# A change to a kernel

A Trainium2 kernel in Tile. Each change is traced through the code before it is run; then its result is given, and at the end why.

## The inputs

From the reference program:

~~~python
D_MODEL = 2048
BATCH = 1
SEQ = 256
DEPTH = 2
DEC_BATCH = 8
DEC_SEQ = 8
PAST_LEN = 256
PAGE_SIZE = 128
N_MIXERS = 2
N_A_LAYERS = (DEPTH + N_MIXERS - 1) // N_MIXERS
N_B_LAYERS = DEPTH // N_MIXERS
CHUNK = 128
A_WIDTH = D_MODEL
A_GROUPS = 16
A_GROUP_DIM = A_WIDTH // A_GROUPS
N_HEADS = 16
HEAD_DIM = D_MODEL // N_HEADS
N_KV_HEADS = 4
Q_PER_KV = N_HEADS // N_KV_HEADS
IDX_HEADS = 16
IDX_DIM = 64
TOPK_MAX = 256
Q_BLOCK = 128
ROPE_THETA = 10000.0
IDX_W_SCALE = (IDX_HEADS * IDX_DIM) ** -0.5
B_Q = N_HEADS * HEAD_DIM
B_KV = N_KV_HEADS * HEAD_DIM
B_IQ = IDX_HEADS * IDX_DIM
B_PROJ = B_Q + 2 * B_KV + B_IQ + IDX_DIM + IDX_HEADS
B_SPLITS = [B_Q, B_Q + B_KV, B_Q + 2 * B_KV, B_Q + 2 * B_KV + B_IQ, B_Q + 2 * B_KV + B_IQ + IDX_DIM]
D_FF = 5632
CONV_WIDTH = 3
EPS = 1e-6
kernel_name = "hybrid_chunkgmlp_dsa_convffn_step"
~~~

The reference program's inputs, by name, type and shape:

~~~text
x_prompt: float32 [1, 256, 2048]
x_sample: float32 [8, 8, 2048]
cache_k: float32 [1, 20, 128, 4, 128]
cache_v: float32 [1, 20, 128, 4, 128]
cache_idx_k: float32 [1, 20, 128, 64]
state_ffn_conv: float32 [2, 8, 2, 11264]
page_table: int32 [8, 2]
a_norm: float32 [1, 2048]
a_w_in: float32 [1, 2048, 4096]
a_v_norm: float32 [1, 2048]
a_w_s: float32 [1, 16, 128, 128]
a_b_s: float32 [1, 16, 128]
a_w_out: float32 [1, 2048, 2048]
b_norm: float32 [1, 2048]
b_w_in: float32 [1, 2048, 4176]
b_q_norm: float32 [1, 128]
b_k_norm: float32 [1, 128]
b_w_o: float32 [1, 2048, 2048]
f_norm: float32 [2, 2048]
f_w_in: float32 [2, 2048, 11264]
f_conv_w: float32 [2, 3, 11264]
f_conv_b: float32 [2, 11264]
f_w_out: float32 [2, 5632, 2048]
~~~

## The kernel

This version passes the check below. Parts that the changes do not touch are left out, as marked.

~~~python
from contextlib import ExitStack
import concourse.bass as bass
import concourse.tile as tile
from concourse import mybir
from concourse._compat import with_exitstack
F32 = mybir.dt.float32
F32R = mybir.dt.float32r
I32 = mybir.dt.int32
AF = mybir.ActivationFunctionType
ALU = mybir.AluOpType
PSUM = bass.MemoryType.PSUM
D = 2048
NK = 16
NT = 320
SEQ = 256
NS = 64
FF = 5632
NFF = 44
EPS = 1e-6
REPL = -3.3e38
FILL = -3.0e38
NEG = -1.0e30
SCALE = 128 ** -0.5
IDXW = (16 * 64) ** -0.5
TOKW = (128, 128, 64)
MAGIC = float(0x5F3759DF)
SLOT = 0.82
BACKLOG = 3.0
AHEAD = 0.3
SLACK = 0.9
STEPS = 2
LATENCY = 0.1
PE = -1
class Task:
    def __init__(self, gen, wake, urgent, t):
        self.gen, self.wake, self.first, self.pe, self.t = gen, wake, urgent, not urgent, t
class Side:
    def __init__(self):
        self.slot = 0
        self.clock = 0.0
        self.tasks = []
        self.flags = set()
        self.load = {}
        self.cur = None
        self.banks = [0.0, 0.0]
    def side_bank(self):
        if self.banks[0] < 1e9:
            self.clock = max(self.clock, self.banks[0])
        self.banks.pop(0)
        self.banks.append(1e9)
    def add(self, gen, delay=0, urgent=False):
        self.tasks.append(Task(gen, self.slot + delay, urgent, self.cur.t if self.cur else 0.0))
    def op(self, key, t):
        c = self.cur
        if key == "pe":
            if c is None:
                return
            self.clock = max(self.clock, c.t) + t
            c.t = self.clock
            return
        free = max(self.load.get(key, 0.0), self.clock)
        if key == "dma":
            self.load[key] = free + t
            if c:
                c.t = max(c.t, free + t + 2.2)
            return
        end = max(free, c.t + LATENCY if c else 0.0) + t
        self.load[key] = end
        if c:
            c.t = end
    def full(self):
        return any(self.load.get(k, 0.0) - self.clock > BACKLOG for k in ("dve", "act"))
    def ready(self, it):
        if self.full():
            return False
        if it.pe:
            return max(it.t, self.banks[0]) <= self.clock - SLACK
        return it.t <= max(self.clock, min(self.load.get(k, 0.0) for k in ("dve", "act"))) + AHEAD
    def pump(self, force=False):
        self.slot += 1
        self.clock += SLOT
        cur, self.tasks = self.tasks, []
        keep = []
        steps = 0
        for it in cur:
            if it.wake <= self.slot and (force or it.first or (self.ready(it) and not (it.pe and steps >= STEPS))):
                self.cur = it
                steps += it.pe
                try:
                    d = next(it.gen)
                    it.wake = self.slot + max(d, 1)
                    it.first = it.first and d == 0
                    it.pe = d == PE
                    keep.append(it)
                except StopIteration:
                    pass
                self.cur = None
                self.banks = [min(b, it.t) for b in self.banks]
            else:
                keep.append(it)
        self.tasks = keep + self.tasks
    def ensure(self, flag):
        n = 0
        while flag not in self.flags:
            self.pump(n > 40)
            n += 1
            assert n < 5000, flag
    def set(self, flag):
        self.flags.add(flag)
class Engine:
    def __init__(self, engine, side, key, price):
        self.engine, self.side, self.key, self.price = engine, side, key, price
    def __getattr__(self, name):
        f = getattr(self.engine, name)
        if name == "value_load":
            return f
        def call(*a, **k):
            out = k["out"] if "out" in k else a[0]
            n = 1
            for d in out.shape[1:]:
                n *= d
            self.side.op(self.key, self.price(name, n))
            return f(*a, **k)
        return call
def pe_price(name, n):
    return max(n * 0.83, 107) * (1 if name == "transpose" else 2) / 1e3
def dve_price(name, n):
    return (n * (0.6 if name in ("tensor_copy", "tensor_scalar", "memset") else 1.04) + 90) / 1e3
def act_price(name, n):
    return (n * 0.83 + 230) / 1e3
def pool_price(name, n):
    return (n * 1.0 + 150) / 1e3
def dma_price(name, n):
    return max(0.55, n * 512 / 360e3)
@with_exitstack
def trunk(ctx: ExitStack, tc: tile.TileContext, i, o):
    nc = tc.nc
    S = Side()
# ... lines 139 to 141 left out
    dve = Engine(nc.vector, S, "dve", dve_price)
    act = Engine(nc.scalar, S, "act", act_price)
    fix = ctx.enter_context(tc.tile_pool(name="fix", bufs=1))
    rawp = ctx.enter_context(tc.tile_pool(name="rawp", bufs=3))
    splp = ctx.enter_context(tc.tile_pool(name="splp", bufs=3))
    mmp = ctx.enter_context(tc.tile_pool(name="mmp", bufs=6, space=PSUM))
    sdp = ctx.enter_context(tc.tile_pool(name="sdp", bufs=2, space=PSUM))
    xT = fix.tile([128, NK, NT], F32, name="xT")
    hh = fix.tile([128, NK, NT], F32R, name="hh")
    hl = fix.tile([128, NK, NT], F32R, name="hl")
    rh, rl, scr = [], [], []
    shared = ExitStack()
    def ring_pool():
        shared.close()
        pool_ = shared.enter_context(tc.tile_pool(name="ring", bufs=1))
        rh[:] = [pool_.tile([128, 4, NT], F32R, name=f"rh{b}") for b in range(3)]
        rl[:] = [pool_.tile([128, 4, NT], F32R, name=f"rl{b}") for b in range(3)]
    def scratch_pool():
        shared.close()
        pool_ = shared.enter_context(tc.tile_pool(name="scratch", bufs=1))
        scr[:] = [pool_.tile([128, 7680], F32, name="scr")]
    AW = 17880
    arena = fix.tile([128, AW], F32, name="arena")
    class Carve:
        def __init__(self, off):
            self.off = off
        def __call__(self, *shape):
            n = 1
            for s in shape:
                n *= s
            a = arena[:, self.off:self.off + n]
            self.off += n
            assert self.off <= AW, self.off
            if len(shape) == 2:
                return a.rearrange("p (a b) -> p a b", b=shape[1])
            if len(shape) == 3:
                return a.rearrange("p (a b c) -> p a b c", b=shape[1], c=shape[2])
            return a
    com = Carve(0)
    ident = com(128)
    ones = com(128)
    gT = com(80)
    sqr = [com(NT) for _ in range(2)]
    acc = com(NT)
    rs = com(NT)
    dg = com(3, 128)
    sm_v, sm_y, sm_t = com(12), com(12), com(12)
    base = com.off
    def wait(flag):
        while flag not in S.flags:
            yield 0
    free = {}
    def take(key, n=1):
        f = free.setdefault(key, list(range(n)))
        while not f:
            yield 0
        return f.pop(0)
    def give(key, b):
        free[key].append(b)
    bank = {}
    def evd(ps):
        S.set(("ev", bank[id(ps)]))
    def sd():
        S.side_bank()
        return sdp.tile([128, 512], F32, name="sd")
    def copy_act(out, in_):
        act.activation(out, in_, AF.Copy)
    def rsqrt(v, y, t):
        dve.tensor_scalar(t.bitcast(I32), v.bitcast(I32), 1, None, op0=ALU.arith_shift_right)
        dve.tensor_scalar(y.bitcast(I32), t.bitcast(I32), -1.0, MAGIC, op0=ALU.mult, op1=ALU.add)
        for _ in range(3):
            dve.tensor_tensor(t, y, y, op=ALU.mult)
            dve.scalar_tensor_tensor(t, t, -0.5, v, op0=ALU.mult, op1=ALU.mult)
            dve.scalar_tensor_tensor(y, t, 1.5, y, op0=ALU.add, op1=ALU.mult)
    def tok_rstd(a, n):
        ps = sd()
        for tt in range(3):
            w = TOKW[tt]
            pe.matmul(ps[0:w, tt:tt + 1], lhsT=a[:, tt * 128:tt * 128 + w], rhs=ones[:, 0:1], start=True, stop=True)
        v = sm_v[:, 0:3]
        dve.tensor_scalar(v[:, 0:2], ps[:, 0:2], 1.0 / n, EPS, op0=ALU.mult, op1=ALU.add)
        dve.tensor_scalar(v[0:64, 2:3], ps[0:64, 2:3], 1.0 / n, EPS, op0=ALU.mult, op1=ALU.add)
        rsqrt(v, sm_y[:, 0:3], sm_t[:, 0:3])
        return sm_y[:, 0:3]
    cnt = {}
    def square_acc(key, src, a):
        k = cnt.get(key, 0)
        cnt[key] = k + 1
        if k == 0:
            act.activation(a, src, AF.Square)
            return None
        b = yield from take("sq", 2)
        act.activation(sqr[b], src, AF.Square)
        return b
    def add_acc(a, b, eng=None):
        if b is not None:
            (eng or dve).tensor_tensor(a, a, sqr[b], op=ALU.add)
            give("sq", b)
    def norm_fin(st):
        r = tok_rstd(acc, D)
        for tt in range(3):
            w = TOKW[tt]
            dve.tensor_scalar(dg[0:w, tt, 0:w], ident[0:w, 0:w], r[0:w, tt:tt + 1], None, op0=ALU.mult)
        yield PE
        ps = sd()
        for tt in range(3):
            w = TOKW[tt]
            pe.matmul(ps[:, tt * 128:tt * 128 + w], lhsT=ones[0:w, :], rhs=dg[0:w, tt, 0:w], start=True, stop=True)
        dve.tensor_copy(rs, ps[:, 0:NT])
        S.set(("rs", st))
    def norm_tile(st, f, src, wait=1):
        g = gT[:, st * 16 + f:st * 16 + f + 1]
        act.activation(hh[:, f], src, AF.Copy, scale=g)
        q = yield from square_acc(("n", st), src, acc)
        yield wait
        dve.scalar_tensor_tensor(hl[:, f], src, g, hh[:, f].bitcast(F32), op0=ALU.mult, op1=ALU.subtract)
        add_acc(acc, q, pool if st == 0 else None)
        S.set(("h", st, f))
        cnt["h", st] = cnt.get(("h", st), 0) + 1
        if cnt["h", st] == NK:
            S.add(norm_fin(st), 2)
    def resid(ps, f, nxt):
        dve.tensor_tensor(xT[:, f], ps[:, 0:NT], xT[:, f], op=ALU.add)
        evd(ps)
        if nxt is None:
            return
        yield 1
        if nxt < 4:
            yield from norm_tile(nxt, f, xT[:, f])
        else:
            yield from final(f)
    groups = []
    def group(w, k0, nk, c0, ncols, rhs, done, start=None):
        groups.append(dict(w=w, k0=k0, nk=nk, c0=c0, nc=ncols, rhs=rhs, done=done, start=start))
    def rhs_x(st):
        def f(kt):
            S.ensure(("h", st, kt))
            return hh[:, kt], hl[:, kt]
        return f
    def rhs_ring(key, blks):
        def f(kt):
            S.ensure((key, kt))
            b = blks[kt // 4]
            return rh[b][:, kt % 4], rl[b][:, kt % 4]
        return f
    def split_in(blk, j, lo=0, hi=NT):
        return rh[blk][:, j, lo:hi], rl[blk][:, j, lo:hi]
    ca = Carve(base)
    v_tok = ca(3, D)
    wsT = ca(16, 128)
    wsS = ca(16, 64)
    gbc = ca(512)
    cvo = ca(512)
    ws8 = cvo[:, 0:128].rearrange("p (g t) -> p g t", t=8)
    m8x8 = cvo[:, 128:192].rearrange("p (b t) -> p b t", t=8)
    bs_flat = ca(2048)
    bs = bs_flat.rearrange("p (g t) -> p g t", t=128)
    acc2 = ca(NT)
    zt = [ca(NT) for _ in range(3)]
    vt = [ca(NT) for _ in range(3)]
    sb = [ca(NT) for _ in range(2)]
    inn = [ca(NT) for _ in range(2)]
    def x_load(f, n):
        sp.dma_start(xT[:, f:f + n], i["xT"][:, f:f + n])
        for k in range(f, f + n):
            x_time[k] = S.load["dma"] + 2.2
    x_time = {}
    def x_tile(f):
        g = gT[:, f:f + 1]
        if f > 3:
            S.cur.t = x_time[f]
            yield 1
        act.activation(hh[:, f], xT[:, f], AF.Copy, scale=g)
        dve.scalar_tensor_tensor(hl[:, f], xT[:, f], g, hh[:, f].bitcast(F32), op0=ALU.mult, op1=ALU.subtract)
        S.set(("h", 0, f))
        yield 1
        q = yield from square_acc(("n", 0), xT[:, f], acc)
        yield 1
        add_acc(acc, q, pool)
        cnt["h", 0] = cnt.get(("h", 0), 0) + 1
        if cnt["h", 0] == NK:
            S.add(norm_fin(0), 2)
    def ws_prep():
        yield from wait(("rs", 0))
        sp.dma_start(wsT, i["a_w_sT"])
        sp.dma_start(bs_flat, i["a_b_s"].rearrange("g t -> (g t)").partition_broadcast(128))
        sp.dma_start(ws8[0:64], i["a_w_s8"])
        sp.dma_start(m8x8[0:64], i["c_m8"])
        yield 1
        pool.affine_select(out=wsT, in_=wsT, pattern=[[0, 16], [1, 128]], compare_op=ALU.is_ge, fill=0.0,
                           base=0, channel_multiplier=-1)
        for b in range(8):
            dve.tensor_tensor(wsS[0:64, :, 8 * b:8 * b + 8], ws8[0:64], m8x8[0:64, b:b + 1, :].to_broadcast([64, 16, 8]),
                              op=ALU.mult)
        yield 1
        S.set("ws")
    def v_tile(f, ps):
        yield from wait(("rs", 0))
        b = yield from take("az", 3)
        z, v = zt[b], vt[b]
        dve.tensor_tensor(z, ps[:, 0:NT], rs, op=ALU.mult)
        evd(ps)
        yield 1
        act.activation(v, z, AF.Gelu_apprx_tanh)
        q = yield from square_acc("v", v, acc2)
        yield PE
        add_acc(acc2, q)
        p2 = sd()
        for tt in range(3):
            w = TOKW[tt]
            pe.transpose(p2[0:w, tt * 128:(tt + 1) * 128], v[:, tt * 128:tt * 128 + w], ident)
        copy_act(v_tok[:, 0:2, f * 128:(f + 1) * 128], p2[:, 0:256].rearrange("p (a b) -> p a b", b=128))
        copy_act(v_tok[0:64, 2, f * 128:(f + 1) * 128], p2[0:64, 256:384])
        give("az", b)
        cnt["vd"] = cnt.get("vd", 0) + 1
        if cnt["vd"] == 16:
            S.add(v_norm(), 2)
    def v_norm():
        r = tok_rstd(acc2, D)
        yield 1
        for tt in range(3):
            w = TOKW[tt]
            for hf in range(2):
                a = v_tok[0:w, tt, hf * 1024:(hf + 1) * 1024]
                dve.tensor_scalar(a, a, r[0:w, tt:tt + 1], None, op0=ALU.mult)
            yield 1
        S.set("vtok")
        for k in range(4):
            c = slice(512 * k, 512 * k + 512)
            sp.dma_start(gbc[0:64], i["a_v_norm"][0, c].partition_broadcast(64))
            yield 1
            dve.tensor_tensor(cvo[0:64], v_tok[0:64, 2, c], gbc[0:64], op=ALU.mult)
            yield 1
            sp.dma_start(o["new_chunk_v_sample"][:, c], cvo[0:64])
            yield 1
        S.set("cv")
    def u_tile(f, ps):
        yield from wait("vtok")
        yield from wait("ws")
        b = yield from take("az", 3)
        e = yield from take("as", 2)
        z, u, s, n = zt[b], vt[b], sb[e], inn[e]
        gv = gT[:, 64 + f:65 + f]
        dve.tensor_tensor(z, ps[:, 0:NT], rs, op=ALU.mult)
        evd(ps)
        p2 = sd()
        for cch in range(2):
            pe.matmul(p2[:, cch * 128:(cch + 1) * 128], lhsT=v_tok[:, cch, f * 128:(f + 1) * 128], rhs=wsT[:, f, :],
                      start=True, stop=True)
        pe.matmul(p2[:, 256:320], lhsT=v_tok[0:64, 2, f * 128:(f + 1) * 128], rhs=wsS[0:64, f, :], start=True, stop=True)
        yield 1
        act.activation(u, z, AF.Gelu_apprx_tanh)
        dve.scalar_tensor_tensor(s[:, 0:256].rearrange("p (c t) -> p c t", t=128),
                                 p2[:, 0:256].rearrange("p (c t) -> p c t", t=128), gv,
                                 bs[:, f:f + 1, :].to_broadcast([128, 2, 128]), op0=ALU.mult, op1=ALU.add)
        dve.scalar_tensor_tensor(s[:, 256:320].rearrange("p (b t) -> p b t", t=8),
                                 p2[:, 256:320].rearrange("p (b t) -> p b t", t=8), gv,
                                 bs[:, f:f + 1, 0:8].to_broadcast([128, 8, 8]), op0=ALU.mult, op1=ALU.add)
        yield 1
        dve.tensor_tensor(n, u, s, op=ALU.mult)
        h, l = split_in(f // 4 % 3, f % 4)
        act.activation(h, n, AF.Copy)
        yield 1
        dve.tensor_tensor(l, n, h.bitcast(F32), op=ALU.subtract)
        give("az", b)
        give("as", e)
        S.set(("us", f))
    def a_start():
        S.add(ws_prep(), 2)
    for q in range(4):
        group(i["a_w_in"], 0, 16, 2048 + 512 * q, 512, rhs_x(0), lambda c, ps, q=q: v_tile(4 * q + c, ps),
              start=a_start if q == 0 else None)
    def a_up(q):
        group(i["a_w_in"], 0, 16, 512 * q, 512, rhs_x(0), lambda c, ps: u_tile(4 * q + c, ps))
    def a_down(k0, nk):
        def rhs(kt):
            f = k0 + kt
            S.ensure(("us", f))
            return rh[f // 4 % 3][:, f % 4], rl[f // 4 % 3][:, f % 4]
        for q in range(4):
            group(i["a_w_out"], k0, nk, 512 * q, 512, rhs,
                  lambda c, ps, q=q: resid(ps, 4 * q + c, 1 if k0 + nk == 16 else None))
    for q in range(3):
        a_up(q)
    a_down(0, 8)
    a_up(3)
    a_down(8, 4)
    a_down(12, 4)
# ... lines 430 to 437 left out
    def f_prep(l):
        sp.dma_start(cwT, i["f_convT"][l])
        sp.dma_start(stT, i["stateT"][l])
        for a in aext:
            dve.memset(a, 0.0)
        yield 1
        S.set(("fprep", l))
    def conv_out(l):
        sp.dma_start(o["new_convT"][l], coll)
        yield 1
        S.set(("convout", l))
    def ff_tile(l, t, c, ps, blk):
        yield from wait(("rs", 1 + 2 * l))
        yield from wait(("fprep", l))
        a, cv = aext[c], cb[c]
        if ("ft", l, c) in cnt:
            yield from wait(("ft", l, cnt["ft", l, c]))
        cnt["ft", l, c] = t
        pool.tensor_copy(a[:, 258:338].rearrange("p (b t) -> p b t", t=10)[:, :, 0:2],
                         stT[:, :, t].rearrange("p (b j) -> p b j", j=2))
        dve.tensor_tensor(a[:, 2:258], ps[:, 0:256], rs[:, 0:256], op=ALU.mult)
        dve.tensor_tensor(a[:, 258:338].rearrange("p (b t) -> p b t", t=10)[:, :, 2:10],
                          ps[:, 256:320].rearrange("p (b t) -> p b t", t=8),
                          rs[:, 256:320].rearrange("p (b t) -> p b t", t=8), op=ALU.mult)
        evd(ps)
        yield 1
        act.activation(cv, a[:, 2:338], AF.Identity, scale=cwT[:, 2, t:t + 1], bias=cwT[:, 3, t:t + 1])
        pool.tensor_copy(coll[:, :, t].rearrange("p (s j) -> p s j", j=2),
                         a[:, 256:346].rearrange("p (s t) -> p s t", t=10)[:, :, 0:2])
# ... lines 467 to 470 left out
        if t < NFF:
            act.activation(sg[c], cv, AF.Silu)
            S.set(("ft", l, t))
            return
        t -= NFF
        b = yield from take("fin", 3)
        n = fin[b]
        dve.tensor_tensor(n[:, 0:256], sg[c][:, 0:256], cv[:, 0:256], op=ALU.mult)
# ... lines 479 to 483 left out
        h, lo = split_in(blk, c)
        act.activation(h, n, AF.Copy)
        yield 1
        dve.tensor_tensor(lo, n, h.bitcast(F32), op=ALU.subtract)
        give("fin", b)
        S.set((("ff", l), t))
        cnt["ff", l] = cnt.get(("ff", l), 0) + 1
        if cnt["ff", l] == NFF:
            S.add(conv_out(l), 2)
    def final(f):
        sp.dma_start(o["yT"][:, f], xT[:, f])
        yield 1
    def f_start(l):
        if l == 0:
            S.ensure("cv")
        S.add(f_prep(l), 3)
    def b_start():
        S.ensure(("convout", 0))
        scratch_pool()
        S.add(b_prep(), 1)
    def ffn(l):
        st = 1 + 2 * l
        chunks = ((0, 1), (2, 3, 4), (5, 6, 7), (8, 9, 10))
        def up(q, half, n):
            group(i["f_w_in"][l], 0, 16, FF * half + 512 * q, 512, rhs_x(st),
                  lambda c, ps: ff_tile(l, NFF * half + 4 * q + c, c, ps, n),
                  start=(lambda: f_start(l)) if q == 0 and half == 0 else None)
        def down(ch):
            def rhs(kt):
                S.ensure((("ff", l), 4 * ch[0] + kt))
                return rh[kt // 4][:, kt % 4], rl[kt // 4][:, kt % 4]
            nxt = (2 + 2 * l) if ch[-1] == 10 else None
            for q in range(4):
                group(i["f_w_out"][l], 4 * ch[0], 4 * len(ch), 512 * q, 512, rhs,
                      lambda c, ps, q=q: resid(ps, 4 * q + c, nxt))
        prev = None
        for ch in chunks:
            for n, q in enumerate(ch):
                up(q, 0, n)
                if n == 0 and prev:
# ... lines 524 to 530 left out
    V = cB(3, 512)
    MM = cB(384)
# ... lines 533 to 544 left out
    qS = [cB(2, 128) for _ in range(2)]
    phase = cB.off
    cI = Carve(phase)
    ikT = cI(NT)
# ... lines 549 to 560 left out
    m8, m8s = cI(8), cI(8)
    def scratch(off, b, n):
        a = scr[0][:, off:off + b * n]
        return a.rearrange("p (a b) -> p a b", b=b) if n > 1 else a
    iqT = lambda k: scratch(1024 * k, 256, 4)
    iqS = lambda: scratch(2048, 64, 8)
    rlu = lambda: scratch(3584, 512, 2)
    ikcT = lambda k: scratch(4608 + 512 * k, 512, 1)
    cA = Carve(phase)
    KTs = [cA(1024) for _ in range(2)]
    Vr = cA(8, 128)
    Sx = [cA(384) for _ in range(3)]
    PT = [cA(384) for _ in range(3)]
# ... lines 574 to 577 left out
    def fold(g):
        sp.dma_start(rC, i["c_rope"][:, :, 0:128])
        sp.dma_start(rS, i["c_rope"][:, :, 128:256])
        sp.dma_start(gq, g.partition_broadcast(128))
        yield 1
        dve.tensor_tensor(rC, rC, gq[:, None, :].to_broadcast([128, 3, 128]), op=ALU.mult)
        for a, b in ((0, 64), (64, 0)):
            dve.tensor_tensor(rS[:, :, a:a + 64], rS[:, :, a:a + 64], gq[:, None, b:b + 64].to_broadcast([128, 3, 64]),
                              op=ALU.mult)
# ... lines 587 to 599 left out
    def rope(src, y, p, n, half, C, Sn):
        d = 2 * half
        sv = src.rearrange("p (h d) -> p h d", d=d)
        yv = y[0:p, 0:n * d].rearrange("p (h d) -> p h d", d=d)
        tv = t2[0:p, 0:n * d].rearrange("p (h d) -> p h d", d=d)
        dve.tensor_tensor(tv[:, :, 0:half], sv[:, :, half:d], Sn[:, None, 0:half].to_broadcast([p, n, half]), op=ALU.mult)
        dve.tensor_tensor(tv[:, :, half:d], sv[:, :, 0:half], Sn[:, None, half:d].to_broadcast([p, n, half]), op=ALU.mult)
        dve.tensor_tensor(yv, sv, C[:, None, :].to_broadcast([p, n, d]), op=ALU.mult)
        dve.tensor_tensor(yv, yv, tv, op=ALU.add)
    def to_tok(tt):
        w = TOKW[tt]
        ps = sd()
        for c in range(4):
            pe.transpose(ps[0:w, c * 128:(c + 1) * 128], tB[c][:, tt * 128:tt * 128 + w], ident)
        return ps
    def to_feat(y, tt):
        w = TOKW[tt]
        ps = sd()
        for c in range(4):
            pe.transpose(ps[:, c * 128:c * 128 + w], y[0:w, c * 128:(c + 1) * 128], ident[0:w, 0:w])
        return ps
    def b_tile(kind, gi, c, ps):
        yield from wait(("rs", 2))
        if c == 0:
            yield from take("tB")
# ... lines 625 to 649 left out
        for tt in range(3):
# ... lines 651 to 671 left out
    def v_group(gi):
        yield from take("tok")
        for tt in range(3):
            w = TOKW[tt]
            ps = to_tok(tt)
            if tt == 2:
                give("tB", 0)
            copy_act(V[0:w, tt], ps[0:w, :])
            yield 1
            sp.dma_start(o["new_v_sample"] if tt == 2 else o["new_v_prompt"][tt * 128:(tt + 1) * 128], V[0:w, tt])
        give("tok", 0)
        S.set("v")
    def qk_group(gi):
        isk = gi < 0
        yield from wait("gk" if isk else "gq")
        if gi > 1:
            yield from wait((("o", gi - 2), 0))
# ... lines 689 to 694 left out
        for tt in range(3):
# ... lines 696 to 728 left out
    def ik_tile(c, ps):
        yield from wait(("rs", 2))
        yield from wait("bprep")
        z = ikT
# ... lines 733 to 735 left out
        p2 = sd()
        for tt in range(3):
# ... lines 738 to 741 left out
        for tt in range(3):
# ... lines 743 to 748 left out
        p2 = sd()
        for tt in range(3):
# ... lines 751 to 754 left out
        p2 = sd()
# ... lines 756 to 759 left out
        p2 = sd()
# ... lines 761 to 766 left out
    def topk(w, m, rounds, rest):
        for r in range(rounds):
            dve.max(out=m, in_=w)
            dve.match_replace(out=w, in_to_replace=m, in_values=w, imm_value=REPL)
            if r % 2:
                yield 1
        if rest:
            dve.max(out=m, in_=w)
            dve.memset(m[:, rest:8], REPL)
            dve.match_replace(out=w, in_to_replace=m, in_values=w, imm_value=REPL)
    def index_prompt():
        yield from wait("ik")
        first = {0: True, 1: True}
        def accum(q, h, src):
            d = sc[:, 0:128] if q == 0 else sc[:, 128:384]
            base_ = d
            if first[q]:
                base_ = CM[:, 128:256] if q == 0 else CM
                first[q] = False
            dve.scalar_tensor_tensor(d, src, iw[:, q, h:h + 1], base_, op0=ALU.mult, op1=ALU.add)
# ... lines 787 to 807 left out
    def index_cache():
        for pr in range(4):
            for j in range(4):
                src = i["cache_ikT"][bass.ds(pages[4 * pr + j], 1)].rearrange("a d t -> (a d) t")
                sp.dma_start(ikcT(pr)[:, j * 128:(j + 1) * 128], src)
            yield 1
        S.set("ikc")
# ... lines 815 to 846 left out
    def index_done():
        yield from wait("mm")
        yield from wait("sm")
        ring_pool()
        S.set("idx")
        for gi in range(4):
            for hf in range(2):
                S.add(attn_sample(gi, hf), 1)
# ... lines 855 to 860 left out
        ps = sd()
# ... lines 862 to 875 left out
        ps = sd()
# ... lines 877 to 881 left out
        ps = sd()
# ... lines 883 to 890 left out
    def done_o(gi):
        cnt["o", gi] = cnt.get(("o", gi), 0) + 1
        if cnt["o", gi] == 6:
            for j in range(4):
                S.set((("o", gi), j))
    def attn_sample(gi, hf):
        vc = slice(gi * 128, gi * 128 + 128)
        kb = yield from take("KT", 2)
        KT = KTs[kb]
        for j in range(8):
            sp.dma_start(KT[:, j * 128:(j + 1) * 128], i["cache_kT"][bass.ds(pages[8 * hf + j], 1), vc, :].rearrange("a d t -> (a d) t"))
        yield from take("Vr")
        t = S.cur.t
        for j in range(8):
            sp.dma_start(Vr[:, j], i["cache_v"][bass.ds(pages[8 * hf + j], 1), :, vc].rearrange("a p d -> (a p) d"))
        tv, S.cur.t = S.cur.t, t
        yield from wait(("q", gi))
        b = yield from take("attn", 3)
        yield PE
        s, pt, m, n, e = Sx[b][:, 0:NT], PT[b], mx[b][:, 0:1], nb[b][:, 0:1], sme[b][:, 0:1]
        q = qS[gi % 2][:, hf]
        ps = sd()
        for c in range(4):
            pe.matmul(ps[32 * c:32 * c + 32, 0:256], lhsT=q[:, 32 * c:32 * c + 32], rhs=KT[:, c * 256:(c + 1) * 256],
                      start=True, stop=True)
        pe.matmul(ps[:, 256:320], lhsT=q, rhs=kT[:, gi, 256:320], start=True, stop=True)
        give("KT", kb)
        dve.tensor_tensor_reduce(out=s, in0=ps[:, 0:NT], in1=Mrep[:, hf], scale=1.0, scalar=FILL, op0=ALU.add, op1=ALU.max,
                                 accum_out=m)
        dve.tensor_scalar(n, m, -SCALE, None, op0=ALU.mult)
        yield 1
        act.activation(s, s, AF.Exp, bias=n, scale=SCALE, accum_out=e)
        yield 1
        dve.reciprocal(e, e)
        dve.tensor_scalar(s, s, e, None, op0=ALU.mult)
        yield PE
        ps = sd()
        pe.transpose(ps[:, 0:128], s[:, 0:128], ident)
        pe.transpose(ps[:, 128:256], s[:, 128:256], ident)
        pe.transpose(ps[0:64, 256:384], s[:, 256:320], ident)
        copy_act(pt[:, 0:256], ps[:, 0:256])
        copy_act(pt[0:64, 256:384], ps[0:64, 256:384])
        S.cur.t = max(S.cur.t, tv)
        yield PE
        yield from wait("v")
        ps = sd()
        pe.matmul(ps[:, 0:128], lhsT=V[0:64, 2, vc], rhs=pt[0:64, 256:384], start=True, stop=False)
        for c in range(4):
            for pg in range(2):
                pe.matmul(ps[:, 32 * c:32 * c + 32], lhsT=Vr[:, 2 * c + pg], rhs=pt[:, pg * 128 + 32 * c:pg * 128 + 32 * c + 32],
                          start=False, stop=(c == 3 and pg == 1))
        give("Vr", 0)
        pv = ps[:, 0:128].rearrange("p (b g t) -> p g b t", g=4, t=8)
        h = rh[gi % 3][:, :, 256 + 32 * hf:288 + 32 * hf].rearrange("p g (b t) -> p g b t", t=8)
        l = rl[gi % 3][:, :, 256 + 32 * hf:288 + 32 * hf].rearrange("p g (b t) -> p g b t", t=8)
        act.activation(h, pv, AF.Copy)
        dve.tensor_tensor(l, pv, h.bitcast(F32), op=ALU.subtract)
        give("attn", b)
        done_o(gi)
    W = i["b_w_in"]
    group(W, 0, 16, 3072, 512, rhs_x(2), lambda c, ps: b_tile("iq", 0, c, ps), start=b_start)
    group(W, 0, 16, 4048, 128, rhs_x(2), ik_tile)
    group(W, 0, 16, 3584, 512, rhs_x(2), lambda c, ps: b_tile("iq", 1, c, ps))
    group(W, 0, 16, 2048, 512, rhs_x(2), lambda c, ps: b_tile("k", -1, c, ps))
    group(W, 0, 16, 2560, 512, rhs_x(2), lambda c, ps: b_tile("v", 0, c, ps))
    def qg(gi):
        group(W, 0, 16, 512 * gi, 512, rhs_x(2), lambda c, ps: b_tile("q", gi, c, ps))
    def og(gi):
        for q in range(4):
            group(i["b_w_o"], 4 * gi, 4, 512 * q, 512, rhs_ring(("o", gi), (gi % 3,)),
                  lambda c, ps, q=q: resid(ps, 4 * q + c, 3 if gi == 3 else None))
    for f, a in ((qg, 0), (qg, 1), (qg, 2), (og, 0), (qg, 3), (og, 1), (og, 2), (og, 3)):
        f(a)
    ffn(1)
    units, halves = [], []
    for gi, g in enumerate(groups):
        ku = 2048 // g["nc"]
        for u in range(0, g["nk"], ku):
            units.append((gi, u, ku))
            for j in range(2):
                halves.append((gi, u, ku, j, len(units) - 1))
    raw, spl = {}, {}
    def dma(n, cuts=None):
        if n >= len(units):
            return
        gi, u, ku = units[n]
        cuts = cuts or ((0, ku),)
        g = groups[gi]
        if n not in raw:
            raw[n] = rawp.tile([128, 2048], F32, name="raw")
        r0 = (g["k0"] + u) * 128
        dst = raw[n].rearrange("p (k c) -> p k c", c=g["nc"])
        for a, b in cuts:
            sp.dma_start(dst[:, a:b], g["w"][r0 + a * 128:r0 + b * 128, g["c0"]:g["c0"] + g["nc"]].rearrange("(k p) c -> p k c", p=128))
    def split(n):
        if n >= len(halves):
            return
        j, un = halves[n][3:]
        h = splp.tile([128, 1024], F32R, name="wh")
        l = splp.tile([128, 1024], F32R, name="wl")
        nc_ = groups[halves[n][0]]["nc"]
        src = raw[un].rearrange("p (k c) -> p k c", c=nc_)
        if un == 0:
            src = src[:, 2 * j:2 * j + 2, :]
        elif nc_ == 512:
            src = src[:, :, 256 * j:256 * j + 256]
        else:
            src = src[:, 8 * j:8 * j + 8, :]
        w = src.shape[2]
        h = h.rearrange("p (k c) -> p k c", c=w)
        l = l.rearrange("p (k c) -> p k c", c=w)
        S.cur = Task(None, 0, True, 0.0)
        if un == 0:
            for k in range(2):
                S.ensure(("h", 0, 2 * j + k))
                act.activation(h[:, k], src[:, k], AF.Copy)
                dve.tensor_tensor(l[:, k], src[:, k], h[:, k].bitcast(F32), op=ALU.subtract)
        else:
            act.activation(h, src, AF.Copy)
            dve.tensor_tensor(l, src, h.bitcast(F32), op=ALU.subtract)
        S.cur = None
        spl[n] = (h, l)
        if j == 1:
            raw.pop(un)
            dma(un + 3)
    ring_pool()
    pool.memset(ones, 1.0)
    sp.dma_start(gT, i["gT"])
    x_load(0, 1)
    dma(0, ((0, 1),))
    x_load(1, 1)
    dma(0, ((1, 2),))
    x_load(2, 2)
    dma(0, ((2, 3),))
    dma(0, ((3, 4),))
    x_load(4, 4)
    dma(1)
    x_load(8, 4)
    dma(2)
    x_load(12, 4)
    sp.dma_start(ident, i["c_ident"])
    dve.memset(sm_v, 1.0)
    act.activation(sm_y[:, 0:1], ones[:, 0:1], AF.Gelu_apprx_tanh)
    ps = sd()
    for _ in range(5):
        pe.matmul(ps[:, 0:128], lhsT=ones, rhs=ones, start=True, stop=True)
    for f in range(16):
        S.add(x_tile(f))
    split(0)
    split(1)
    nbank = 0
    for n, (gi, u, ku, j, un) in enumerate(halves):
        g = groups[gi]
        split(n + 2)
        if u == 0 and j == 0:
            if g["start"]:
                g["start"]()
            g["ps"] = [None] * (g["nc"] // 128)
        h, l = spl.pop(n)
        if un == 0:
            todo = [(c, c, kk, 2 * j + kk) for kk in range(2) for c in range(4)]
        elif g["nc"] == 512:
            todo = [(2 * j + e, e, kk, u + kk) for e in range(2) for kk in range(4)]
        else:
            todo = [(0, 0, kk, u + 8 * j + kk) for kk in range(8)]
        for m, (c, e, kk, kt) in enumerate(todo):
            if kt == 0:
                if nbank >= 6:
                    S.ensure(("ev", nbank - 6))
                g["ps"][c] = mmp.tile([128, 512], F32, name="mm")
                bank[id(g["ps"][c])] = nbank
                nbank += 1
            xh, xl = g["rhs"](kt)
            wh = h[:, kk, e * 128:e * 128 + 128]
            wl = l[:, kk, e * 128:e * 128 + 128]
            out = g["ps"][c][:, 0:NT]
            last = kt == g["nk"] - 1
            pe.matmul(out, lhsT=wh, rhs=xh, start=(kt == 0), stop=False)
            pe.matmul(out, lhsT=wh, rhs=xl, start=False, stop=False)
            pe.matmul(out, lhsT=wl, rhs=xh, start=False, stop=last)
            if last:
                S.add(g["done"](c, g["ps"][c]), urgent=True)
            if m % 2:
                S.pump()
    while S.tasks:
        S.pump()
    shared.close()
def _constants():
    import numpy as np
    def table(d, w):
        half = d // 2
        inv = (10000.0 ** (-np.arange(half) * (2.0 / d))).astype(np.float32)
        p = np.arange(128)
        pos = np.stack([p, 128 + p, 256 + p % 8], 1).astype(np.float32)
        ang = (pos[:, :, None] * inv[None, None, :]).astype(np.float32)
        c, s = np.cos(ang), np.sin(ang)
        return np.concatenate([c, c], -1), np.concatenate([-s, s], -1)
# ... lines 1088 to 1105 left out
def kernel(**inputs):
# ... lines 1107 to 1110 left out
    a = {
        "xT": np.concatenate([v["x_prompt"].reshape(SEQ, D), v["x_sample"].reshape(NS, D)]).reshape(NT, NK, 128).transpose(2, 1, 0),
        "cache_kT": v["cache_k"].reshape(-1, 128, 512).transpose(0, 2, 1),
        "cache_v": v["cache_v"].reshape(-1, 128, 512),
        "cache_ikT": np.tile(v["cache_idx_k"].reshape(-1, 128, 64).transpose(0, 2, 1), (1, 2, 1)),
        "stateT": v["state_ffn_conv"].reshape(2, 16, 88, 128).transpose(0, 3, 1, 2),
        "page_table": v["page_table"].reshape(1, 16),
        "gT": np.concatenate([v["a_norm"], v["f_norm"][0:1], v["b_norm"], v["f_norm"][1:2], v["a_v_norm"]]).reshape(80, 128).T,
        "a_w_in": v["a_w_in"][0],
        "a_v_norm": v["a_v_norm"],
        "a_w_sT": v["a_w_s"][0].transpose(2, 0, 1),
        "a_w_s8": np.tile(v["a_w_s"][0][:, 0:8, 0:8].transpose(2, 0, 1), (8, 1, 1)),
# ... lines 1123 to 1134 left out
    outs = {
        "yT": (128, NK, NT),
        "new_k_prompt": (SEQ, 512),
        "new_v_prompt": (SEQ, 512),
        "new_idx_k_prompt": (SEQ, 64),
        "new_k_sample": (NS, 512),
        "new_v_sample": (NS, 512),
# ... lines 1142 to 1144 left out
    }
    nc = bacc.Bacc("TRN2", target_bir_lowering=False, num_devices=1)
    ins = {k: nc.dram_tensor(k, x.shape, mybir.dt.from_np(x.dtype), kind="ExternalInput").ap() for k, x in a.items()}
    res = {k: nc.dram_tensor("out_" + k, s, F32, kind="ExternalOutput").ap() for k, s in outs.items()}
    with tile.TileContext(nc) as tc:
        with tc.manual_schedule():
            trunk(tc, ins, res)
# ... lines 1152 to 1155 left out
    return (
        y[0:SEQ].reshape(1, SEQ, D),
        y[SEQ:].reshape(8, 8, D),
        r["new_k_prompt"].reshape(1, 1, 2, 128, 4, 128),
        r["new_v_prompt"].reshape(1, 1, 2, 128, 4, 128),
# ... lines 1161 to 1169 left out
~~~

## The check

Each version is built for the chip and then run in the instruction-level simulator with its race detector on. The run must end, and the outputs must be finite and agree with the reference within bounds. A version can fail by a data race, a semaphore race, a deadlock, NaN or inf, wrong values, a read of memory that it has not written, or a refusal by the build. The simulator fills memory that was never written with NaN and refuses most reads of bytes that still belong to an earlier tile. Tile gives a tile its slot at its first write; tiles of one tag take their slots in the order in which the code first writes them, while other ready work may be reordered; a deadlock over slots is found when the kernel is built.

## Change 1, to the kernel above

~~~diff
--- before.py
+++ after.py
@@ -76,9 +76,9 @@
         if it.pe:
             return max(it.t, self.banks[0]) <= self.clock - SLACK
         return it.t <= max(self.clock, min(self.load.get(k, 0.0) for k in ("dve", "act"))) + AHEAD
-    def pump(self, force=False):
+    def pump(self, force=False, dt=SLOT):
         self.slot += 1
-        self.clock += SLOT
+        self.clock += dt
         cur, self.tasks = self.tasks, []
         keep = []
         steps = 0
@@ -149,13 +149,18 @@
     xT = fix.tile([128, NK, NT], F32, name="xT")
     hh = fix.tile([128, NK, NT], F32R, name="hh")
     hl = fix.tile([128, NK, NT], F32R, name="hl")
-    rh, rl, scr = [], [], []
+    rh, rl, scr, hs = [], [], [], []
     shared = ExitStack()
     def ring_pool():
         shared.close()
+        hs.clear()
         pool_ = shared.enter_context(tc.tile_pool(name="ring", bufs=1))
         rh[:] = [pool_.tile([128, 4, NT], F32R, name=f"rh{b}") for b in range(3)]
         rl[:] = [pool_.tile([128, 4, NT], F32R, name=f"rl{b}") for b in range(3)]
+    def pairs_pool():
+        shared.close()
+        pool_ = shared.enter_context(tc.tile_pool(name="pairs", bufs=1))
+        hs[:] = [pool_.tile([128, NK, 128], F32R, name="hs")]
     def scratch_pool():
         shared.close()
         pool_ = shared.enter_context(tc.tile_pool(name="scratch", bufs=1))
@@ -184,6 +189,7 @@
     sqr = [com(NT) for _ in range(2)]
     acc = com(NT)
     rs = com(NT)
+    rT = com(3)
     dg = com(3, 128)
     sm_v, sm_y, sm_t = com(12), com(12), com(12)
     base = com.off
@@ -213,7 +219,7 @@
             dve.tensor_tensor(t, y, y, op=ALU.mult)
             dve.scalar_tensor_tensor(t, t, -0.5, v, op0=ALU.mult, op1=ALU.mult)
             dve.scalar_tensor_tensor(y, t, 1.5, y, op0=ALU.add, op1=ALU.mult)
-    def tok_rstd(a, n):
+    def tok_rstd(a, n, y):
         ps = sd()
         for tt in range(3):
             w = TOKW[tt]
@@ -221,8 +227,7 @@
         v = sm_v[:, 0:3]
         dve.tensor_scalar(v[:, 0:2], ps[:, 0:2], 1.0 / n, EPS, op0=ALU.mult, op1=ALU.add)
         dve.tensor_scalar(v[0:64, 2:3], ps[0:64, 2:3], 1.0 / n, EPS, op0=ALU.mult, op1=ALU.add)
-        rsqrt(v, sm_y[:, 0:3], sm_t[:, 0:3])
-        return sm_y[:, 0:3]
+        rsqrt(v, y, sm_t[:, 0:3])
     cnt = {}
     def square_acc(key, src, a):
         k = cnt.get(key, 0)
@@ -238,7 +243,8 @@
             (eng or dve).tensor_tensor(a, a, sqr[b], op=ALU.add)
             give("sq", b)
     def norm_fin(st):
-        r = tok_rstd(acc, D)
+        tok_rstd(acc, D, rT)
+        r = rT
         for tt in range(3):
             w = TOKW[tt]
             dve.tensor_scalar(dg[0:w, tt, 0:w], ident[0:w, 0:w], r[0:w, tt:tt + 1], None, op0=ALU.mult)
@@ -260,6 +266,10 @@
         cnt["h", st] = cnt.get(("h", st), 0) + 1
         if cnt["h", st] == NK:
             S.add(norm_fin(st), 2)
+    def fold_s(ps, out):
+        copy_act(out, ps[64:128])
+        dve.tensor_tensor(out, out, ps[0:64], op=ALU.add)
+        evd(ps)
     def resid(ps, f, nxt):
         dve.tensor_tensor(xT[:, f], ps[:, 0:NT], xT[:, f], op=ALU.add)
         evd(ps)
@@ -272,17 +282,19 @@
             yield from final(f)
     groups = []
     def group(w, k0, nk, c0, ncols, rhs, done, start=None):
-        groups.append(dict(w=w, k0=k0, nk=nk, c0=c0, nc=ncols, rhs=rhs, done=done, start=start))
+        groups.append(dict(w=w, k0=k0, nk=nk, c0=c0, nc=ncols, rhs=rhs, done=done, start=start, wide=False))
+    def wide(w, k0, nk, c0, rhs, done, start=None):
+        groups.append(dict(w=w, k0=k0, nk=nk, c0=c0, nc=512, rhs=rhs, done=done, start=start, wide=True))
     def rhs_x(st):
         def f(kt):
             S.ensure(("h", st, kt))
-            return hh[:, kt], hl[:, kt]
+            return hh[:, kt], hl[:, kt], hs[0][:, kt] if hs else None
         return f
     def rhs_ring(key, blks):
         def f(kt):
             S.ensure((key, kt))
             b = blks[kt // 4]
-            return rh[b][:, kt % 4], rl[b][:, kt % 4]
+            return rh[b][:, kt % 4], rl[b][:, kt % 4], None
         return f
     def split_in(blk, j, lo=0, hi=NT):
         return rh[blk][:, j, lo:hi], rl[blk][:, j, lo:hi]
@@ -296,7 +308,9 @@
     m8x8 = cvo[:, 128:192].rearrange("p (b t) -> p b t", t=8)
     bs_flat = ca(2048)
     bs = bs_flat.rearrange("p (g t) -> p g t", t=128)
-    acc2 = ca(NT)
+    vsq = ca(3, 4)
+    vrT = ca(3)
+    junk = arena[:, ca.off + 1920:ca.off + 2432]
     zt = [ca(NT) for _ in range(3)]
     vt = [ca(NT) for _ in range(3)]
     sb = [ca(NT) for _ in range(2)]
@@ -313,6 +327,8 @@
             yield 1
         act.activation(hh[:, f], xT[:, f], AF.Copy, scale=g)
         dve.scalar_tensor_tensor(hl[:, f], xT[:, f], g, hh[:, f].bitcast(F32), op0=ALU.mult, op1=ALU.subtract)
+        copy_act(hs[0][:, f, 0:64], hh[:, f, SEQ:NT].bitcast(F32))
+        copy_act(hs[0][:, f, 64:128], hl[:, f, SEQ:NT].bitcast(F32))
         S.set(("h", 0, f))
         yield 1
         q = yield from square_acc(("n", 0), xT[:, f], acc)
@@ -335,35 +351,34 @@
                               op=ALU.mult)
         yield 1
         S.set("ws")
-    def v_tile(f, ps):
+    def v_out(q, tt, ps):
         yield from wait(("rs", 0))
-        b = yield from take("az", 3)
-        z, v = zt[b], vt[b]
-        dve.tensor_tensor(z, ps[:, 0:NT], rs, op=ALU.mult)
-        evd(ps)
-        yield 1
-        act.activation(v, z, AF.Gelu_apprx_tanh)
-        q = yield from square_acc("v", v, acc2)
-        yield PE
-        add_acc(acc2, q)
-        p2 = sd()
-        for tt in range(3):
-            w = TOKW[tt]
-            pe.transpose(p2[0:w, tt * 128:(tt + 1) * 128], v[:, tt * 128:tt * 128 + w], ident)
-        copy_act(v_tok[:, 0:2, f * 128:(f + 1) * 128], p2[:, 0:256].rearrange("p (a b) -> p a b", b=128))
-        copy_act(v_tok[0:64, 2, f * 128:(f + 1) * 128], p2[0:64, 256:384])
-        give("az", b)
+        w = TOKW[tt]
+        v, a = v_tok[0:w, tt, 512 * q:512 * q + 512], vsq[0:w, tt, q:q + 1]
+        if tt == 2:
+            fold_s(ps, v)
+            yield 1
+            act.activation(v, v, AF.Gelu_apprx_tanh, scale=rT[0:w, tt:tt + 1])
+        else:
+            act.activation(v, ps, AF.Gelu_apprx_tanh, scale=rT[0:w, tt:tt + 1])
+            evd(ps)
+        yield 1
+        act.activation(junk[0:w], v, AF.Square, accum_out=a)
         cnt["vd"] = cnt.get("vd", 0) + 1
-        if cnt["vd"] == 16:
+        if cnt["vd"] == 12:
             S.add(v_norm(), 2)
     def v_norm():
-        r = tok_rstd(acc2, D)
+        v = sm_v[:, 0:3]
+        dve.tensor_tensor(vsq[:, :, 0:2], vsq[:, :, 0:2], vsq[:, :, 2:4], op=ALU.add)
+        dve.tensor_tensor(v, vsq[:, :, 0], vsq[:, :, 1], op=ALU.add)
+        dve.tensor_scalar(v, v, 1.0 / D, EPS, op0=ALU.mult, op1=ALU.add)
+        rsqrt(v, vrT, sm_t[:, 0:3])
         yield 1
         for tt in range(3):
             w = TOKW[tt]
             for hf in range(2):
                 a = v_tok[0:w, tt, hf * 1024:(hf + 1) * 1024]
-                dve.tensor_scalar(a, a, r[0:w, tt:tt + 1], None, op0=ALU.mult)
+                dve.tensor_scalar(a, a, vrT[0:w, tt:tt + 1], None, op0=ALU.mult)
             yield 1
         S.set("vtok")
         for k in range(4):
@@ -409,15 +424,16 @@
     def a_start():
         S.add(ws_prep(), 2)
     for q in range(4):
-        group(i["a_w_in"], 0, 16, 2048 + 512 * q, 512, rhs_x(0), lambda c, ps, q=q: v_tile(4 * q + c, ps),
-              start=a_start if q == 0 else None)
+        wide(i["a_w_in"], 0, 16, 2048 + 512 * q, rhs_x(0), lambda tt, ps, q=q: v_out(q, tt, ps),
+             start=a_start if q == 0 else None)
     def a_up(q):
-        group(i["a_w_in"], 0, 16, 512 * q, 512, rhs_x(0), lambda c, ps: u_tile(4 * q + c, ps))
+        group(i["a_w_in"], 0, 16, 512 * q, 512, rhs_x(0), lambda c, ps: u_tile(4 * q + c, ps),
+              start=ring_pool if q == 0 else None)
     def a_down(k0, nk):
         def rhs(kt):
             f = k0 + kt
             S.ensure(("us", f))
-            return rh[f // 4 % 3][:, f % 4], rl[f // 4 % 3][:, f % 4]
+            return rh[f // 4 % 3][:, f % 4], rl[f // 4 % 3][:, f % 4], None
         for q in range(4):
             group(i["a_w_out"], k0, nk, 512 * q, 512, rhs,
                   lambda c, ps, q=q: resid(ps, 4 * q + c, 1 if k0 + nk == 16 else None))
@@ -511,7 +527,7 @@
         def down(ch):
             def rhs(kt):
                 S.ensure((("ff", l), 4 * ch[0] + kt))
-                return rh[kt // 4][:, kt % 4], rl[kt // 4][:, kt % 4]
+                return rh[kt // 4][:, kt % 4], rl[kt // 4][:, kt % 4], None
             nxt = (2 + 2 * l) if ch[-1] == 10 else None
             for q in range(4):
                 group(i["f_w_out"][l], 4 * ch[0], 4 * len(ch), 512 * q, 512, rhs,
@@ -990,7 +1006,7 @@
         l = splp.tile([128, 1024], F32R, name="wl")
         nc_ = groups[halves[n][0]]["nc"]
         src = raw[un].rearrange("p (k c) -> p k c", c=nc_)
-        if un == 0:
+        if groups[halves[n][0]]["wide"]:
             src = src[:, 2 * j:2 * j + 2, :]
         elif nc_ == 512:
             src = src[:, :, 256 * j:256 * j + 256]
@@ -1013,7 +1029,7 @@
         if j == 1:
             raw.pop(un)
             dma(un + 3)
-    ring_pool()
+    pairs_pool()
     pool.memset(ones, 1.0)
     sp.dma_start(gT, i["gT"])
     x_load(0, 1)
@@ -1030,6 +1046,7 @@
     x_load(12, 4)
     sp.dma_start(ident, i["c_ident"])
     dve.memset(sm_v, 1.0)
+    dve.memset(vsq, 1.0)
     act.activation(sm_y[:, 0:1], ones[:, 0:1], AF.Gelu_apprx_tanh)
     ps = sd()
     for _ in range(5):
@@ -1038,39 +1055,57 @@
         S.add(x_tile(f))
     split(0)
     split(1)
-    nbank = 0
+    banks = [0]
+    def new_bank():
+        n = banks[0]
+        if n >= 6:
+            S.ensure(("ev", n - 6))
+        t = mmp.tile([128, 512], F32, name="mm")
+        bank[id(t)] = n
+        banks[0] += 1
+        return t
     for n, (gi, u, ku, j, un) in enumerate(halves):
         g = groups[gi]
         split(n + 2)
         if u == 0 and j == 0:
             if g["start"]:
                 g["start"]()
-            g["ps"] = [None] * (g["nc"] // 128)
+            g["ps"] = {}
         h, l = spl.pop(n)
-        if un == 0:
-            todo = [(c, c, kk, 2 * j + kk) for kk in range(2) for c in range(4)]
+        if g["wide"]:
+            todo = [(tt, tt, kk, u + 2 * j + kk) for tt in range(3) for kk in range(2)]
         elif g["nc"] == 512:
             todo = [(2 * j + e, e, kk, u + kk) for e in range(2) for kk in range(4)]
         else:
             todo = [(0, 0, kk, u + 8 * j + kk) for kk in range(8)]
         for m, (c, e, kk, kt) in enumerate(todo):
             if kt == 0:
-                if nbank >= 6:
-                    S.ensure(("ev", nbank - 6))
-                g["ps"][c] = mmp.tile([128, 512], F32, name="mm")
-                bank[id(g["ps"][c])] = nbank
-                nbank += 1
-            xh, xl = g["rhs"](kt)
-            wh = h[:, kk, e * 128:e * 128 + 128]
-            wl = l[:, kk, e * 128:e * 128 + 128]
-            out = g["ps"][c][:, 0:NT]
-            last = kt == g["nk"] - 1
-            pe.matmul(out, lhsT=wh, rhs=xh, start=(kt == 0), stop=False)
-            pe.matmul(out, lhsT=wh, rhs=xl, start=False, stop=False)
-            pe.matmul(out, lhsT=wl, rhs=xh, start=False, stop=last)
+                g["ps"][c] = new_bank()
+            out = g["ps"][c]
+            xh, xl, xs = g["rhs"](kt)
+            first, last = kt == 0, kt == g["nk"] - 1
+            if g["wide"]:
+                wh, wl = h[:, kk], l[:, kk]
+                if c < 2:
+                    t = slice(128 * c, 128 * c + 128)
+                    pe.matmul(out, lhsT=xh[:, t], rhs=wh, start=first, stop=False)
+                    pe.matmul(out, lhsT=xl[:, t], rhs=wh, start=False, stop=False)
+                    pe.matmul(out, lhsT=xh[:, t], rhs=wl, start=False, stop=last)
+                else:
+                    pe.matmul(out, lhsT=xs, rhs=wh, start=first, stop=False)
+                    pe.matmul(out, lhsT=xs, rhs=wl, start=False, stop=last)
+            else:
+                wh = h[:, kk, e * 128:e * 128 + 128]
+                wl = l[:, kk, e * 128:e * 128 + 128]
+                out = out[:, 0:NT]
+                pe.matmul(out, lhsT=wh, rhs=xh, start=first, stop=False)
+                pe.matmul(out, lhsT=wh, rhs=xl, start=False, stop=False)
+                pe.matmul(out, lhsT=wl, rhs=xh, start=False, stop=last)
             if last:
                 S.add(g["done"](c, g["ps"][c]), urgent=True)
-            if m % 2:
+            if g["wide"]:
+                S.pump(dt=0.7 if c < 2 else 0.45)
+            elif m % 2:
                 S.pump()
     while S.tasks:
         S.pump()
~~~

### Trace

1. Hunks in order.
- `pump` gains `dt`, which feeds only the build-time clock.
- `pairs_pool` allocates `hs`, [128,16,128] F32R. `ring_pool` clears the list.
- `rT = com(3)` moves `base` by 3 words. `tok_rstd` writes a caller's `y`, and `norm_fin` passes `rT`.
- `fold_s` adds two partition halves of a PSUM tile.
- `wide` groups are added, and the rhs functions return triples.
- `acc2` leaves; `vsq`, `vrT` and the alias `junk` arrive.
- `x_tile` fills `hs`.
- `v_out` replaces `v_tile`, and `v_norm` reads `vsq`.
- The v groups become wide, and `a_up(0)` starts with `ring_pool`.
- `split`, the bank bookkeeping and the matmul loop change.

2. Does `dt` alter meaning? It changes which tasks are ready, but flags such as `wait(("rs", 0))` still gate them. It closes as a cost-model change only.

3. Space. `hs` takes 16·128·4 = 8192 B. The ring takes 6·4·320·4 = 30720 B, so the shared region does not grow.
The fixed pools are 61440 (xT, hh, hl) + 71520 (arena) + 24576 (raw) + 24576 (wh, wl). With the ring this gives 212832 B, against about 208 KiB. `AW` is unchanged, so the peak is the old one.

4. Arena offsets. `com` is 128+128+80+640+320+320+3+384+36 = 2039. The A phase adds 6144+2048+1024+512+512+2048 = 12288, then 12+3, so `ca.off` is 14342 when `junk` is made. The rest is 960+960+640+640 = 3200, ending at 17542, below 17880.
The f and b carves also start at `base`, 3 words higher. Their full totals are in left-out lines, so `assert self.off <= AW` cannot be evaluated for them; this remains an open risk and not a finding.

5. `junk` spans 14342+1920 = 16262 to 16774. `zt` ends at 15302, `vt` at 16262 and `sb` at 16902, so `junk` lies wholly in `sb`. Can a live `s` be overwritten? `u_tile` begins with `wait("vtok")`, set by `v_norm`, which is added only at `vd == 12`, after all Square instructions are issued. The later DVE write of `sb` overlaps the same arena tile, so its dependency is tracked. It closes.

6. Who writes `hs`? `x_tile` writes `hs[0][:, f, 0:64]` from `hh[:, f, 256:320]` and columns 64:128 from `hl`, both before `S.set(("h", 0, f))`. The ACT read of `hl` follows the DVE write in program order as a tracked dependency. `rhs_x` ensures the flag before using `hs[0][:, kt]`. The sources are already F32R values, so copying keeps them. All 128 columns of every f are written.

7. Lifetime of `hs`. `ring_pool` runs at the first half of `a_up(0)`, after the last wide half has issued its matmuls. All 16 `x_tile` tasks have passed their `hs` writes by then, because kt = 15 was ensured. Could new ring tiles land on unread bytes? The pool close makes the tiles' release depend on their readers, the same mechanism that separates ring and scratch. Rhs calls from there on return None for `xs`, used only by wide groups. `wide` is False for all of them.

8. Split shapes. For a wide unit `ku` = 4, `src[:, 2j:2j+2, :]` is [128,2,512] and `w` = 512, so h becomes [128,2,512], exactly 1024 elements. Half j = 0 holds kt u, u+1; j = 1 holds u+2, u+3. `todo` uses `u + 2 * j + kk`. First: u=0, j=0, kt 0,1. Middle: u=8, j=0, kt 8,9. Last: u=12, j=1, kt 14,15. The cut DMA of unit 0 still covers rows 0 to 3.

9. Three `wh` buffers: `split(n + 2)` needs the slot of n−1, whose matmuls are already issued. No cycle over slots appears.

10. Matmuls. For c<2, lhsT is [128,128], rhs [128,512], and out [128,512] fp32, exactly one bank. The terms are xh·wh, xl·wh and xh·wl, the old three. For c=2, `xs` gives rows 0:64 = hh·(wh+wl) and rows 64:128 = hl·(wh+wl). The fold adds a small extra term hl·wl, which improves the product. `start=first` appears only on the first matmul at kt 0 of each bank. Different tt use different banks, so no group clears another's written bits, a danger that the Trainium skill's PSUM page describes.

11. Bank rotation. The v groups take banks 0-2, 3-5, 6-8, 9-11. Bank 6 ensures `("ev", 0)`, which needs `("rs", 0)`. `norm_fin(0)` follows the sixteen x tiles and uses only `sd` banks, so forced pumping reaches it. `bank[id(t)]` stays unique because `g["ps"]` keeps each tile. The u groups continue at bank 12 with one counter.

12. `fold_s`: ACT reads PSUM partitions 64:128 and writes SBUF partitions 0:64. Is the shift legal? Both starts are quadrant aligned, and ScalarE may read PSUM. The Vector page treats input and output start quadrants as separate quantities, though for another engine; for ACT the Trainium skill does not forbid or spell it out. The encoding has one start address per operand and one channel count, which fits. The DVE add then takes one SBUF and one PSUM input, and it reads `out`, so it cannot overlap ACT's read of the bank. `evd` follows both.

13. `v_out` values. `rT[0:w, tt]` is the per-token rstd with tokens on partitions, the same quantity that `dg` spreads into `rs`. It is written before `("rs", 0)` is set. `norm_fin(1)` rewrites it only after the residuals, far after v. Columns 2048+512q land in `v_tok` columns 512q, the layout that `u_tile` reads. `evd` precedes only flag consumers; the ACT read is already emitted.

14. Sums. Does `accum_out` overwrite the 1.0 put in by `memset(vsq, 1.0)`? `attn_sample` reuses its three `sme` buffers with no printed clear and divides by e, which fits overwriting. Each `vsq[0:w, tt, q]` is written once. Rows 64:128 of tt 2 keep 1.0, so nothing unwritten is read. `v_norm` forms s0+s2, s1+s3, then their sum: four quarters, divided by 2048, plus EPS.

15. `sm_v` after `v_norm` holds 4/2048+EPS in rows 64:128 of column 2. The next `tok_rstd` leaves it there, positive, so `rsqrt` stays finite. Those rows are never used in `dg[0:64]`.

16. Removed names. `v_tile`, `acc2` and key "v" vanish; `take("az")` stays in `u_tile`. All printed rhs functions return triples. `cvo` aliases `ws8`: `ws_prep` starts soon after `("rs", 0)` and is emitted well before `v_norm`, which needs all twelve outputs, up to 192 pumps.

17. Forecast. No printed line leads to a fault. The riskiest new access is the shared region handed from `hs` to the ring, closed by `start=ring_pool if q == 0` after the last wide matmul. What remains open is the unseen f and b carve totals with their three extra words, and the ACT partition shift. A pass is expected.

Verdict before the run: it passes the check (chance of passing: 82 in 100).

### Result

The version passed the check. It also gave the right result on a Trainium2 chip.

## Why change 1 passed

A near version read memory that it had not written, or went out of bounds:

~~~text
RuntimeError: Attempt to read data for sbuf tensor arena_75 (id: 9) accessed memory that's partially uninitialized
~~~

From that version to this one:

~~~diff
--- before.py
+++ after.py
@@ -1047,4 +1047,5 @@
     sp.dma_start(ident, i["c_ident"])
     dve.memset(sm_v, 1.0)
+    dve.memset(vsq, 1.0)
     act.activation(sm_y[:, 0:1], ones[:, 0:1], AF.Gelu_apprx_tanh)
     ps = sd()
~~~

The tightest place is the `tt == 2` part of `vsq`. In `v_out`, `vsq[0:w, tt, q:q + 1]` receives `accum_out`. At `tt == 2`, `w` is 64, so the four sums fill rows 0 to 63 only. `v_norm` then reads every row: `dve.tensor_tensor(vsq[:, :, 0:2], vsq[:, :, 0:2], vsq[:, :, 2:4], op=ALU.add)`.

Before that add, rows 64 to 127 at `tt == 2` have one writer, `dve.memset(vsq, 1.0)`. It is emitted before any group runs, and Tile tracks the write, so the sums come later. Those rows carry 4/2048 + EPS into `sm_v`, stay positive through `rsqrt`, and are never applied, because the scaling uses `vrT[0:w, tt:tt + 1]`.

The near version lacks exactly that memset and stops on an `arena_75` read that is "partially uninitialized". The message does not name the instruction; it is likely this first add. The rule comes from the check and the message: every byte that an input operand of a Vector instruction such as this add covers must have been written. The kernel before the change wrote column 2 of `sm_v` in rows 0 to 63 only, under `dve.memset(sm_v, 1.0)`.

The handover of `hs` to the ring also holds: `ring_pool` is called after the last wide half has emitted its matmuls.

The trace in hindsight. The forecast was right. Step 14 decided it: it names `memset(vsq, 1.0)` and says that rows 64:128 of tt 2 keep 1.0, which is the line the near version lacks. The recounted offsets (2039, 14342, `junk` 16262 to 16774), the 212832 bytes and the bank order agree with the code. Step 7 rested on an assumption about how closing a pool orders its readers. Step 16 rested on an estimate of pumps for the `cvo` overlap, since no flag orders it. Step 4 left the f and b carve totals open, and the build settles them. The chip run settles the partition shift in `fold_s` for this case. The closing step ranked the `hs` handover as riskiest, although the near run broke at `vsq`.

To carry over. When per-column sums written over `0:w` rows replace a tile that was filled whole, check that every row a later full-height operand reads has a writer, for the short token tile above all.
